# A change to a kernel

A Trainium2 kernel in Tile. Each change is traced through the code before it is run; then its result is given, and at the end why.

## The inputs

From the reference program:

~~~python
D_MODEL = 1024
BATCH = 1
SEQ = 1024
DEPTH = 1
PLE_DIM = 256
D_FF = 2816
SSM_GROUP_CH = 16
SSM_GROUPS = 32
D_SSM = SSM_GROUPS * SSM_GROUP_CH
SSM_STATE = 64
GMLP_HEADS = 8
GMLP_HEAD_DIM = 64
D_GMLP = GMLP_HEADS * GMLP_HEAD_DIM
CHUNK = 128
D_IN = D_SSM + 2 * D_GMLP + 2 * D_MODEL
LN_EPS = 1e-5
DEEPNORM_ALPHA = (2.0 * DEPTH) ** 0.25
DEEPNORM_BETA = (8.0 * DEPTH) ** -0.25
kernel_name = "hybrid_s5_gmlp_macaron_deepnorm"
_first_inputs = setup_inputs
_narrow_inputs = setup_inputs
~~~

The reference program's inputs, by name, type and shape:

~~~text
x: float32 [1, 1024, 1024]
p: float32 [1, 1, 1024, 256]
ffn1_w_in: float32 [1, 1024, 5632]
ffn1_w_out: float32 [1, 2816, 1024]
ln1_g: float32 [1, 1024]
ln1_b: float32 [1, 1024]
mix_w_in: float32 [1, 1024, 3584]
ssm_lambda_re: float32 [1, 32, 64]
ssm_lambda_im: float32 [1, 32, 64]
ssm_log_dt: float32 [1, 32]
ssm_b_re: float32 [1, 32, 64, 16]
ssm_b_im: float32 [1, 32, 64, 16]
ssm_c_re: float32 [1, 32, 16, 64]
ssm_c_im: float32 [1, 32, 16, 64]
ssm_d: float32 [1, 512]
ssm_glu_w: float32 [1, 512, 512]
ssm_glu_b: float32 [1, 512]
gmlp_ln_g: float32 [1, 512]
gmlp_ln_b: float32 [1, 512]
gmlp_w_s: float32 [1, 8, 128, 128]
gmlp_b_s: float32 [1, 8, 128]
up_a: float32 [1, 512, 1024]
up_b: float32 [1, 512, 1024]
mix_w_out: float32 [1, 1024, 1024]
ln2_g: float32 [1, 1024]
ln2_b: float32 [1, 1024]
ffn2_w_in: float32 [1, 1024, 5632]
ffn2_w_out: float32 [1, 2816, 1024]
ln3_g: float32 [1, 1024]
ln3_b: float32 [1, 1024]
ple_w_proj: float32 [1, 256, 1024]
ple_w_gate: float32 [1, 1024, 1024]
~~~

## The kernel

This version passes the check below. Parts that the changes do not touch are left out, as marked.

~~~python
import math
from contextlib import ExitStack
import concourse.bass as bass
import concourse.tile as tile
from concourse import mybir
from concourse.masks import make_identity
from concourse._compat import with_exitstack
F32 = mybir.dt.float32
F32R = mybir.dt.float32r
I32 = mybir.dt.int32
AF = mybir.ActivationFunctionType
ALU = mybir.AluOpType
PSUM = bass.MemoryType.PSUM
DRAM = bass.MemoryType.DRAM
P = 128
T = 1024
D = 1024
NT = T // P
# ... lines 19 to 24 stand in the diff
NS = 64
QS = 8
NCK = T // QS
DS = NG * CH
HEADS = 8
HD = 64
CHUNK = 128
# ... lines 32 to 37 stand in the diff
def hybrid_layer(ctx, tc, t, out):
    nc = tc.nc
    DVE, ACT, POOL, PE = nc.vector, nc.scalar, nc.gpsimd, nc.tensor
# ... lines 41 to 47 stand in the diff
    dram = ctx.enter_context(tc.tile_pool(name="dram", bufs=1, space=DRAM))
    def bank(name):
        return ps.tile([P, 512], F32, name=name, tag="mm")
    def tbank(name):
        return pst.tile([P, 512], F32, name=name, tag="tr")
# ... lines 53 to 58 stand in the diff
        unit_at[key] = len(units)
        units.append((key, pieces))
    def cols(w, c0, n):
        return w[:, c0:c0 + n].rearrange("(k p) c -> p k c", p=P)
    def ffn_units(nm, w_in, w_out):
        def io(f):
            add_unit((nm, "g", f), [(0, 1024, cols(w_in, f * P, P))])
            add_unit((nm, "u", f), [(0, 1024, cols(w_in, FF + f * P, P))])
        def oo(f):
            add_unit((nm, "o", f), [(0, 1024, w_out[f * P:(f + 1) * P, :])])
        for step in ffn_steps():
            if step[0] == "h":
                io(step[1])
            else:
                for f in step[1]:
# ... lines 74 to 80 stand in the diff
            if gi < len(groups) and f > groups[gi][-1]:
                steps.append(("o", groups[gi]))
                gi += 1
        while gi < len(groups):
            steps.append(("o", groups[gi]))
            gi += 1
        return steps
# ... lines 88 to 92 left out
    ffn_units("f1", w1i, w1o)
    for nm, c0 in (("zv", 2 * DS), ("za", 0), ("zu", DS)):
        for q in range(4):
            add_unit((nm, q), [(0, 1024, wm[q * 256:(q + 1) * 256, c0:c0 + 512].rearrange("(k p) c -> p k c", p=P))])
# ... lines 97 to 109 stand in the diff
            m = step[1]
            add_unit(("up", m), [(0, 512, cols(upa, m * P, P)), (512, 512, cols(upb, m * P, P))])
        else:
            for m in step[1]:
                add_unit(("mo", m), [(0, 1024, wmo[m * P:(m + 1) * P, :])])
    ffn_units("f2", w2i, w2o)
    for dh in range(2):
        for q in range(4):
# ... lines 118 to 139 stand in the diff
        hi, lo = made.pop(key)
        v = lambda a: a.rearrange("p (k c) -> p k c", c=inner)
        return v(hi), v(lo)
    ident = const.tile([P, P], F32, name="ident")
    make_identity(nc, ident)
    def load_ln(p, g, b, n, nm):
        gt = p.tile([P, n], F32, name=f"lng_{nm}", tag="lng")
        bt = p.tile([P, n], F32, name=f"lnb_{nm}", tag="lnb")
# ... lines 148 to 153 stand in the diff
        st = small.tile([P, 2, 6], F32, name=f"st_{nm}", tag="st")
        for i in range(nst):
            DVE.bn_stats(out=st[:, i, :], in_=y[:, i * 512:(i + 1) * 512])
# ... lines 157 to 176 stand in the diff
            for i in range(4):
                k = 4 * q + i
                PE.transpose(tb[:, i * P:(i + 1) * P], src[:, k * P:(k + 1) * P], ident)
# ... lines 180 to 191 stand in the diff
        for si, step in enumerate(steps):
            if step[0] == "h":
                f = step[1]
                wg, wu = unit((nm, "g", f), P), unit((nm, "u", f), P)
                gt = gp.tile([P, 2, T], F32R, name=f"g_{nm}_{f}", tag="g")
# ... lines 197 to 202 stand in the diff
                    sg = tmp.tile([P, 512], F32, name=f"sg_{nm}_{f}_{h}", tag="sg")
                    ACT.activation(out=sg, in_=pg, func=AF.Silu)
# ... lines 205 to 210 stand in the diff
                             after if si == len(steps) - 1 else None, f"{nm}_{fs[0]}")
                first = False
    def out_products(pairs, xa, first, after, nm):
        for tt in range(NT):
            ts_ = slice(tt * P, (tt + 1) * P)
            for dh in range(2):
                ds_ = slice(dh * 512, (dh + 1) * 512)
                po = bank(f"po_{nm}_{tt}_{dh}")
                three(po, [((g[:, 0, ts_], g[:, 1, ts_]), (w[0][:, 0, ds_], w[1][:, 0, ds_])) for g, w in pairs])
                if first:
                    DVE.scalar_tensor_tensor(out=xa[:, tt, ds_], in0=xa[:, tt, ds_], scalar=ALPHA, in1=po,
                                             op0=ALU.mult, op1=ALU.add)
                else:
# ... lines 224 to 266 stand in the diff
        wsn = wraw_p.tile([P, 1024], F32, name="wsn", tag="raw").rearrange("p (h s) -> p h s", s=CHUNK)
# ... lines 268 to 349 stand in the diff
    ab_stack = ExitStack()
    ab_p = ab_stack.enter_context(pool("ab", side="right"))
    yah = ab_p.tile([P, 4, T], F32R, name="yah")
    yal = ab_p.tile([P, 4, T], F32R, name="yal")
    ybh = ab_p.tile([P, 4, T], F32R, name="ybh")
    ybl = ab_p.tile([P, 4, T], F32R, name="ybl")
    for h in range(2):
        for j in range(4):
            tb = tbank(f"yb_{h}_{j}")
            for i in range(4):
                PE.transpose(tb[:, i * P:(i + 1) * P], u[:, 4 * h + i, j * P:(j + 1) * P], ident)
            hs = slice(h * 512, (h + 1) * 512)
# ... lines 362 to 372 stand in the diff
        steps = up_steps()
        for si, step in enumerate(steps):
            if step[0] == "h":
                m = step[1]
                w = unit(("up", m), P)
                mt = gp.tile([P, 2, T], F32R, name=f"mix_{m}", tag="g")
                mixed[m] = mt
                for h in range(2):
                    hs = slice(h * 512, (h + 1) * 512)
                    sg = tmp.tile([P, 2, 512], F32, name=f"sgm_{m}_{h}", tag="sg")
                    nc.sync.dma_start(out=sg, in_=sig_d[m, h])
                    pb, pa = bank(f"pub_{m}_{h}"), bank(f"pua_{m}_{h}")
                    three(pb, [((w[0][:, 4 + k, :], w[1][:, 4 + k, :]), (ybh[:, k, hs], ybl[:, k, hs])) for k in range(4)])
                    three(pa, [((w[0][:, k, :], w[1][:, k, :]), (yah[:, k, hs], yal[:, k, hs])) for k in range(4)])
                    DVE.tensor_tensor(out=sg[:, 1, :], in0=sg[:, 1, :], in1=pb, op=ALU.mult)
                    DVE.tensor_tensor(out=sg[:, 0, :], in0=sg[:, 0, :], in1=pa, op=ALU.mult)
                    DVE.tensor_tensor(out=sg[:, 0, :], in0=sg[:, 0, :], in1=sg[:, 1, :], op=ALU.add)
                    split(mt[:, 0, hs], mt[:, 1, hs], sg[:, 0, :])
            else:
                ms = step[1]
                last = si == len(steps) - 1
                if last:
                    ab_stack.close()
                    xt_p = ctx.enter_context(pool("xt2", side="right"))
                    xh = xt_p.tile([P, KD, T], F32R, name="xh2")
# ... lines 398 to 432 stand in the diff
                three(pp, [((pth[:, k, ts_], ptl[:, k, ts_]), (wp[0][:, k, :], wp[1][:, k, :])) for k in range(2)])
                sg = tmp.tile([P, 512], F32, name=f"ple_{dh}_{tt}", tag="sg")
                ACT.activation(out=sg, in_=pg, func=AF.Sigmoid)
# ... lines 436 to 445 stand in the diff
    with pool("sprm") as sp:
        w = sp.tile([P, 40, NP_], F32, name="sprm_w")
        used = [0]
        def new():
            used[0] += 1
            return w[:, used[0] - 1, :]
        def tt(op, a, b, o=None):
            o = new() if o is None else o
            DVE.tensor_tensor(out=o, in0=a, in1=b, op=op)
            return o
        def tsc(a, s1, op0, s2=None, op1=None, o=None):
            o = new() if o is None else o
            if op1 is None:
# ... lines 459 to 462 left out
        def stt(a, s, b, op0, op1, o=None):
            o = new() if o is None else o
            DVE.scalar_tensor_tensor(out=o, in0=a, scalar=s, in1=b, op0=op0, op1=op1)
            return o
        mul = lambda a, b, o=None: tt(ALU.mult, a, b, o)
        add = lambda a, b, o=None: tt(ALU.add, a, b, o)
        sub = lambda a, b, o=None: tt(ALU.subtract, a, b, o)
        lre, lim, ldt = new(), new(), new()
        nc.gpsimd.dma_start(out=lre, in_=t["ssm_lambda_re"][0].rearrange("(t a) p -> (a p) t", a=2),
                            allow_slow_non_contiguous=True)
        nc.gpsimd.dma_start(out=lim, in_=t["ssm_lambda_im"][0].rearrange("(t a) p -> (a p) t", a=2),
                            allow_slow_non_contiguous=True)
        ldt_v = t["ssm_log_dt"][0].rearrange("(t a) -> a t", a=2)
# ... lines 476 to 481 stand in the diff
            keep_ = used[0]
            res = new()
            x = tsc(x, -170.0, ALU.max, 170.0, ALU.min)
            n = rint(tsc(x, 1.4426950408889634, ALU.mult))
            r = stt(n, -0.693359375, x, ALU.mult, ALU.add)
            r = stt(n, 2.12194440e-4, r, ALU.mult, ALU.add, r)
            q = tsc(r, 1.0 / 5040, ALU.mult)
            for c in (1.0 / 720, 1.0 / 120, 1.0 / 24, 1.0 / 6, 0.5, 1.0):
                stt(q, c, r, ALU.add, ALU.mult, q)
            tsc(q, 1.0, ALU.add, o=q)
            n1 = rint(tsc(n, 0.5, ALU.mult))
            n2 = sub(n, n1)
            for m in (n1, n2):
                e = new()
                tsc(m, 127.0, ALU.add, 8388608.0, ALU.mult, e.bitcast(I32))
                mul(q, e, q)
# ... lines 498 to 501 left out
        mag = exp(mul(lre, dt))
        th = mul(lim, dt)
# ... lines 504 to 515 left out
        tsc(c_, 1.0, ALU.add, o=c_)
# ... lines 517 to 529 left out
        pr, pi = pw[:, 0], pw[:, 1]
# ... lines 531 to 537 left out
        while n < QS:
            shp = [P, NP_, n]
            x1, x2 = big[:, 0, :, 0:n], big[:, 1, :, 0:n]
# ... lines 541 to 550 left out
        m8 = keep("mag8", [P, NP_])
# ... lines 552 to 557 left out
        for lev in range(-3, 7):
# ... lines 559 to 562 left out
            else:
                mul(cr, cr, b1)
                mul(ci, ci, b2)
                sub(b1, b2, orr)
                stt(cr, 2.0, ci, ALU.mult, ALU.mult, oi)
            mul(orr, orr, b1)
            mul(oi, oi, b2)
            add(b1, b2, b1)
            tsc(b1, -0.5, ALU.mult, 1.5, ALU.add, b1)
            mul(orr, b1, orr)
            mul(oi, b1, oi)
            cr, ci = orr, oi
        nr = tsc(ar, -1.0, ALU.add)
        den = mul(lre, lre)
        d2 = mul(lim, lim)
        add(den, d2, den)
        DVE.reciprocal(out=den, in_=den)
        q1, q2 = mul(nr, lre), mul(ai, lim)
        add(q1, q2, q1)
        cfr = mul(q1, den, q1)
        q3 = mul(ai, lre, q2)
# ... lines 584 to 592 stand in the diff
        cfi_b = cfi.unsqueeze(2).to_broadcast(shp)
        mul(cfr_b, bl[:, 0], bb[:, 0])
        mul(cfi_b, bl[:, 1], bb[:, 1])
        sub(bb[:, 0], bb[:, 1], bb[:, 0])
        mul(cfr_b, bl[:, 1], bb[:, 1])
# ... lines 598 to 623 stand in the diff
    pw, bb, ct, rot, m8, dm = (par[k] for k in ("pw", "bb", "ct", "rot", "mag8", "dm"))
    wt = sp.tile([P, 2 * SL, 2, P], F32, name="ssm_wt")
    ca = sp.tile([P, 2, SL, 2, QS, CH], F32, name="ssm_ca")
    cbd = sp.tile([P, 2, SL, 2, CH], F32, name="ssm_cbd")
    dmat = sp.tile([P, QS, SG * CH], F32, name="ssm_dmat")
    for z in (wt, ca, cbd, dmat):
        POOL.memset(z, 0.0)
    for sl in range(NG // SG):
        t0 = sl * SL
        tsl = slice(t0, t0 + SL)
        def tmp(nm, n=SL * P):
            return sp.tile([P, n], F32, name=f"ssm_{nm}_{sl}", tag=nm)
        def cmul(eng, or_, oi, ar, ai, br, bi, x1, x2, conj=False):
            eng.tensor_tensor(out=x1, in0=ar, in1=br, op=ALU.mult)
            eng.tensor_tensor(out=x2, in0=ai, in1=bi, op=ALU.mult)
            eng.tensor_tensor(out=or_, in0=x1, in1=x2, op=ALU.add if conj else ALU.subtract)
            eng.tensor_tensor(out=x1, in0=ai, in1=br, op=ALU.mult)
            eng.tensor_tensor(out=x2, in0=ar, in1=bi, op=ALU.mult)
            eng.tensor_tensor(out=oi, in0=x1, in1=x2, op=ALU.subtract if conj else ALU.add)
        shp = [P, SL, QS, CH]
        v4 = lambda a: a.rearrange("p (t s i) -> p t s i", t=SL, i=CH)
        px1, px2 = tmp("px1"), tmp("px2")
# ... lines 646 to 648 left out
        pr, pi = pw[:, 0, tsl, 0:QS], pw[:, 1, tsl, 0:QS]
        cmul(POOL, v4(qm[:, 0, :]), v4(qm[:, 1, :]), bc_s(pr), bc_s(pi), bc_i(bb[:, 0, tsl, :]), bc_i(bb[:, 1, tsl, :]),
             v4(px1), v4(px2))
        tb = tbank(f"ssm_wt_{sl}")
        for ri in range(2):
# ... lines 654 to 657 left out
        for a in range(2):
            hs = slice(a * NS, (a + 1) * NS)
            ACT.copy(out=wt[:, :, a, hs], in_=tv[:, :, hs])
        pr, pi = pw[:, 0, tsl, 1:QS + 1], pw[:, 1, tsl, 1:QS + 1]
        for a in range(2):
            hp = slice(a * NS, (a + 1) * NS)
            ACT.copy(out=cbd[hp, 0, :, a, :], in_=ct[hp, 0, tsl, :])
            ACT.mul(out=cbd[hp, 1, :, a, :], in_=ct[hp, 1, tsl, :], mul=-1.0)
        ctr, cti = bc_i(ct[:, 0, tsl, :]), bc_i(ct[:, 1, tsl, :])
        POOL.tensor_tensor(out=v4(px1), in0=bc_s(pr), in1=ctr, op=ALU.mult)
        POOL.tensor_tensor(out=v4(px2), in0=bc_s(pi), in1=cti, op=ALU.mult)
        for a in range(2):
            hp = slice(a * NS, (a + 1) * NS)
            POOL.tensor_tensor(out=ca[hp, 0, :, a, :, :], in0=v4(px1)[hp], in1=v4(px2)[hp], op=ALU.subtract)
        POOL.tensor_tensor(out=v4(px1), in0=bc_s(pi), in1=ctr, op=ALU.mult)
        POOL.tensor_tensor(out=v4(px2), in0=bc_s(pr), in1=cti, op=ALU.mult)
        POOL.tensor_tensor(out=px1, in0=px1, in1=px2, op=ALU.add)
        for a in range(2):
            hp = slice(a * NS, (a + 1) * NS)
            ACT.mul(out=ca[hp, 1, :, a, :, :], in_=v4(px1)[hp], mul=-1.0)
        kb = tbank(f"ssm_k_{sl}")
        for tl in range(SL):
            o = kb[:, tl * 2 * CH:(tl + 1) * 2 * CH]
            for ri in range(2):
                PE.matmul(o, lhsT=qm[:, ri, tl * P:(tl + 1) * P], rhs=cbd[:, ri, tl].rearrange("p a i -> p (a i)"),
                          start=(ri == 0), stop=(ri == 1))
        kt = tmp("kt", SG * CH)
        ACT.copy(out=kt, in_=kb[:, 0:SG * CH])
# ... lines 686 to 692 stand in the diff
        er, ei = v3(e[:, 0, :]), v3(e[:, 1, :])
        for ri, o in ((0, er), (1, ei)):
            DVE.tensor_copy(out=o[:, :, 0:1], in_=rot[:, ri, 0, tsl].unsqueeze(2))
        n = 1
        for lev in range(7):
            s3 = [P, SL, n]
            rr = rot[:, 0, lev, tsl].unsqueeze(2).to_broadcast(s3)
            rim = rot[:, 1, lev, tsl].unsqueeze(2).to_broadcast(s3)
# ... lines 701 to 739 stand in the diff
        "ffn2_w_in", "ffn2_w_out", "ln3_g", "ln3_b", "ple_w_proj", "ple_w_gate"]
def kernel(**inputs):
    import numpy as _np
    import concourse.bacc as _bacc
    import concourse.tile as _tile
    from concourse import mybir as _mybir
    from concourse.bass_utils import run_bass_kernel_spmd as _run
    nc = _bacc.Bacc("TRN2", target_bir_lowering=False, num_devices=1)
    arrays, aps = {}, {}
    for name in _INS:
        a = _np.ascontiguousarray(inputs[name])
# ... lines 751 to 757 stand in the diff
~~~

## The check

Each version is built for the chip and then run in the instruction-level simulator with its race detector on. The run must end, and the outputs must be finite and agree with the reference within bounds. A version can fail by a data race, a semaphore race, a deadlock, NaN or inf, wrong values, a read of memory that it has not written, or a refusal by the build. The simulator fills memory that was never written with NaN and refuses most reads of bytes that still belong to an earlier tile. Tile gives a tile its slot at its first write; tiles of one tag take their slots in the order in which the code first writes them, while other ready work may be reordered; a deadlock over slots is found when the kernel is built.

## Change 1, to the kernel above

~~~diff
--- before.py
+++ after.py
@@ -19,6 +19,7 @@
 KD = D // P
 FF = 2816
 NF = FF // P
+LGRP = 4
 FGRP = 2
 NG = 32
 CH = 16
@@ -32,6 +33,7 @@
 EPS = 1e-5
 ALPHA = 2.0 ** 0.25
 WBUFS = 5
+RAWBUFS = 2
 AHEAD = 3
 MAGIC = 12582912.0
 @with_exitstack
@@ -41,7 +43,7 @@
     def pool(name, bufs=1, side="left", **kw):
         return tc.tile_pool(name=name, bufs=bufs, side=side, **kw)
     const = ctx.enter_context(pool("const"))
-    wraw_p = ctx.enter_context(pool("wraw", 2))
+    wraw_p = ctx.enter_context(pool("wraw", RAWBUFS))
     wsp_p = ctx.enter_context(pool("wsp", WBUFS))
     ps = ctx.enter_context(tc.tile_pool(name="ps", bufs=6, space=PSUM))
     pst = ctx.enter_context(tc.tile_pool(name="pst", bufs=2, space=PSUM))
@@ -53,6 +55,22 @@
     def split(hi, lo, src):
         ACT.copy(out=hi, in_=src)
         DVE.tensor_sub(out=lo, in0=src, in1=hi.bitcast(F32))
+    pe_us = [0.0]
+    put_off = []
+    def defer(us, key, fn):
+        put_off.append((pe_us[0] + us, key, fn))
+    def run_due(due):
+        i = 0
+        while i < len(put_off):
+            if due(put_off[i]):
+                put_off.pop(i)[2]()
+                i = 0
+            else:
+                i += 1
+    def tick():
+        run_due(lambda e: e[0] <= pe_us[0])
+    def need(*keys):
+        run_due(lambda e: e[1] in keys)
     units, unit_at = [], {}
     made = {}
     def add_unit(key, pieces):
@@ -74,7 +92,7 @@
                     oo(f)
     def ffn_steps():
         steps, done = [], 0
-        groups = [list(range(i, min(i + FGRP, NF))) for i in range(0, NF, FGRP)]
+        groups = [list(range(i, i + FGRP)) for i in range(0, NF - LGRP, FGRP)] + [list(range(NF - LGRP, NF))]
         gi = 0
         for f in range(NF):
             steps.append(("h", f))
@@ -97,13 +115,15 @@
     for m in range(KD):
         for nm, c0 in (("ga", 3 * DS), ("gb", 3 * DS + D)):
             add_unit((nm, m), [(0, 1024, cols(wm, c0 + m * P, P))])
+    for q in range(2):
+        add_unit(("gl", q), [(0, 1024, t["ssm_glu_w"][0][q * 256:(q + 1) * 256, :].rearrange("(k p) c -> p k c", p=P))])
     def up_steps():
         steps = []
         for m in range(KD):
             steps.append(("h", m))
-            if m >= 2 and m % 2 == 0:
+            if m in (2, 4):
                 steps.append(("o", [m - 2, m - 1]))
-        steps.append(("o", [KD - 2, KD - 1]))
+        steps.append(("o", list(range(4, KD))))
         return steps
     for step in up_steps():
         if step[0] == "h":
@@ -118,22 +138,28 @@
             add_unit(("pg", dh, q), [(0, 1024, wpg[q * 256:(q + 1) * 256, dh * 512:(dh + 1) * 512]
                                       .rearrange("(k p) c -> p k c", p=P))])
         add_unit(("pp", dh), [(0, 1024, wpp[:, dh * 512:(dh + 1) * 512].rearrange("(k p) c -> p k c", p=P))])
-    next_unit = [0]
-    def make_units(upto):
-        while next_unit[0] <= min(upto, len(units) - 1):
-            i = next_unit[0]
-            key, pieces = units[i]
+    loaded = []
+    def load_units(upto):
+        while len(loaded) <= min(upto, len(units) - 1):
+            i = len(loaded)
             raw = wraw_p.tile([P, 1024], F32, name=f"wr{i}", tag="raw")
-            for o, n, src in pieces:
+            for o, n, src in units[i][1]:
                 dst = raw[:, o:o + n]
                 if len(src.shape) == 3:
                     dst = dst.rearrange("p (k c) -> p k c", c=src.shape[2])
                 nc.sync.dma_start(out=dst, in_=src)
+            loaded.append(raw)
+    n_split = [0]
+    def make_units(upto):
+        while n_split[0] <= min(upto, len(units) - 1):
+            i = n_split[0]
+            load_units(i)
             hi = wsp_p.tile([P, 1024], F32R, name=f"wh{i}", tag="hi")
             lo = wsp_p.tile([P, 1024], F32R, name=f"wl{i}", tag="lo")
-            split(hi, lo, raw)
-            made[key] = (hi, lo)
-            next_unit[0] += 1
+            split(hi, lo, loaded[i])
+            made[units[i][0]] = (hi, lo)
+            n_split[0] += 1
+            load_units(i + RAWBUFS)
     def unit(key, inner):
         i = unit_at[key]
         make_units(i + AHEAD)
@@ -148,6 +174,7 @@
         nc.gpsimd.dma_start(out=gt, in_=g[0].partition_broadcast(P))
         nc.gpsimd.dma_start(out=bt, in_=b[0].partition_broadcast(P))
         return gt, bt
+    RS = POOL
     small = ctx.enter_context(pool("small", 3))
     def layer_norm(y, n, gb, nm):
         nst = n // 512
@@ -157,20 +184,17 @@
         mv = small.tile([P, 2], F32, name=f"mv_{nm}", tag="mv")
         DVE.bn_aggr(out=mv, in_=st[:, :nst, :].rearrange("p a b -> p (a b)"))
         r = small.tile([P, 4], F32, name=f"rs_{nm}", tag="rs")
-        v, h, yv, tt_ = r[:, 0:1], r[:, 1:2], r[:, 2:3], r[:, 3:4]
-        DVE.tensor_scalar(out=v, in0=mv[:, 1:2], scalar1=EPS, scalar2=None, op0=ALU.add)
-        DVE.tensor_scalar(out=h, in0=v, scalar1=-0.5, scalar2=None, op0=ALU.mult)
-        DVE.tensor_scalar(out=tt_.bitcast(I32), in0=v.bitcast(I32), scalar1=1, scalar2=None,
-                          op0=ALU.logical_shift_right)
-        DVE.tensor_scalar(out=yv.bitcast(I32), in0=tt_.bitcast(I32), scalar1=-1.0, scalar2=float(0x5F3759DF),
-                          op0=ALU.mult, op1=ALU.add)
-        for _ in range(4):
-            DVE.tensor_tensor(out=tt_, in0=yv, in1=yv, op=ALU.mult)
-            DVE.tensor_tensor(out=tt_, in0=tt_, in1=h, op=ALU.mult)
-            DVE.scalar_tensor_tensor(out=yv, in0=tt_, scalar=1.5, in1=yv, op0=ALU.add, op1=ALU.mult)
-        DVE.tensor_scalar(out=y, in0=y, scalar1=mv[:, 0:1], scalar2=yv, op0=ALU.subtract, op1=ALU.mult)
-        DVE.tensor_tensor(out=y, in0=y, in1=gb[0], op=ALU.mult)
-        DVE.tensor_tensor(out=y, in0=y, in1=gb[1], op=ALU.add)
+        h, rv, w = r[:, 0:1], r[:, 1:2], r[:, 2:3]
+        RS.tensor_scalar(out=h, in0=mv[:, 1:2], scalar1=EPS, scalar2=0.5, op0=ALU.add, op1=ALU.mult)
+        RS.tensor_scalar(out=rv.bitcast(I32), in0=h.bitcast(I32), scalar1=-0.5, scalar2=float(0x5F3759DF - (1 << 22) - (1 << 31)),
+                         op0=ALU.mult, op1=ALU.add)
+        for _ in range(3):
+            RS.tensor_tensor(out=w, in0=rv, in1=rv, op=ALU.mult)
+            RS.tensor_scalar(out=w, in0=w, scalar1=h, scalar2=-1.5, op0=ALU.mult, op1=ALU.add)
+            RS.tensor_tensor(out=rv, in0=w, in1=rv, op=ALU.mult)
+        DVE.scalar_tensor_tensor(out=y, in0=y, scalar=mv[:, 0:1], in1=gb[0], op0=ALU.subtract, op1=ALU.mult)
+        ACT.mul(out=y, in_=y, mul=rv)
+        POOL.tensor_tensor(out=y, in0=y, in1=gb[1], op=ALU.add)
     def to_T(src, xh, xl, tt, nm):
         for q in range(2):
             tb = tbank(f"xt_{nm}_{tt}_{q}")
@@ -180,12 +204,14 @@
             split(xh[:, 4 * q:4 * q + 4, tt * P:(tt + 1) * P], xl[:, 4 * q:4 * q + 4, tt * P:(tt + 1) * P],
                   tb.rearrange("p (k c) -> p k c", c=P))
     def three(acc, terms):
+        tick()
         n = len(terms)
+        pe_us[0] += 3 * n * 0.216
         for i, ((ah, al), (bh, bl)) in enumerate(terms):
             PE.matmul(acc, lhsT=ah, rhs=bh, start=(i == 0), stop=False)
             PE.matmul(acc, lhsT=ah, rhs=bl, start=False, stop=False)
             PE.matmul(acc, lhsT=al, rhs=bh, start=False, stop=(i == n - 1))
-    def ffn(nm, xh, xl, xa, gp, tmp, after):
+    def ffn(nm, xh, xl, xa, gp, tmp, after, hooks={}):
         g_t = {}
         first = True
         steps = ffn_steps()
@@ -197,6 +223,7 @@
                 g_t[f] = gt
                 for h in range(2):
                     hs = slice(h * 512, (h + 1) * 512)
+                    need(*[("x", i) for i in range(4 * h, 4 * h + 4)])
                     pg, pu = bank(f"pg_{nm}_{f}_{h}"), bank(f"pu_{nm}_{f}_{h}")
                     for acc, w in ((pg, wg), (pu, wu)):
                         three(acc, [((w[0][:, k, :], w[1][:, k, :]), (xh[:, k, hs], xl[:, k, hs])) for k in range(KD)])
@@ -205,6 +232,8 @@
                     gf = tmp.tile([P, 512], F32, name=f"gf_{nm}_{f}_{h}", tag="gf")
                     DVE.scalar_tensor_tensor(out=gf, in0=sg, scalar=0.5, in1=pu, op0=ALU.mult, op1=ALU.mult)
                     split(gt[:, 0, hs], gt[:, 1, hs], gf)
+                if f in hooks:
+                    hooks[f]()
             else:
                 fs = step[1]
                 out_products([(g_t.pop(f), unit((nm, "o", f), T)) for f in fs], xa, first,
@@ -224,43 +253,61 @@
                     DVE.tensor_tensor(out=xa[:, tt, ds_], in0=xa[:, tt, ds_], in1=po, op=ALU.add)
             if after is not None:
                 after(tt)
+    par = {}
     xt_stack = ExitStack()
     xt_p = xt_stack.enter_context(pool("xt1", side="right"))
     xh = xt_p.tile([P, KD, T], F32R, name="xh")
     xl = xt_p.tile([P, KD, T], F32R, name="xl")
     x1_d = dram.tile([NT, P, D], F32, name="x1_d")
-    with pool("xa1", side="right") as xa_p:
+    xa_stack = ExitStack()
+    if True:
+        xa_p = xa_stack.enter_context(pool("xa1", side="right"))
         xa = xa_p.tile([P, NT, D], F32, name="xa1")
         x_v = t["x"][0].rearrange("(n p) d -> n p d", p=P)
         for tt in range(NT):
             nc.sync.dma_start(out=xa[:, tt, :], in_=x_v[tt])
             if tt == 3:
-                make_units(1)
-        for tt in range(NT):
+                load_units(1)
+        for tt in range(4):
             to_T(xa[:, tt, :], xh, xl, tt, "x0")
-        with pool("g1", 3) as gp, pool("t1", 2) as tmp, pool("ln1") as lnp:
-            gb = load_ln(lnp, t["ln1_g"], t["ln1_b"], D, "1")
-            par = ssm_params(nc, tc, const, pool, t, ident, tbank)
+        make_units(1)
+        for tt in range(4, NT):
+            defer(3.0 + 2.0 * (tt - 4), ("x", tt), lambda tt=tt: to_T(xa[:, tt, :], xh, xl, tt, "x0"))
+        with pool("g1", 4) as gp, pool("t1", 2) as tmp, ExitStack() as late:
+            gb = []
+            prm = ssm_params(nc, const, pool, t, ident, tbank, par)
             def after1(tt):
                 layer_norm(xa[:, tt, :], D, gb, f"1_{tt}")
-                to_T(xa[:, tt, :], xh, xl, tt, "x1")
                 nc.gpsimd.dma_start(out=x1_d[tt], in_=xa[:, tt, :])
-            ffn("f1", xh, xl, xa, gp, tmp, after1)
+                defer(9.0, ("x", tt), lambda: to_T(xa[:, tt, :], xh, xl, tt, "x1"))
+            ffn("f1", xh, xl, xa, gp, tmp, after1,
+                {1: lambda: next(prm), 3: lambda: next(prm),
+                 6: lambda: gb.extend(load_ln(late.enter_context(pool("ln1")), t["ln1_g"], t["ln1_b"], D, "1"))})
     sig_d = dram.tile([KD, 2, P, 2, 512], F32, name="sig_d")
-    glu_w = t["ssm_glu_w"][0]
     slots_stack = ExitStack()
-    z16 = slots_stack.enter_context(pool("z16", 3))
+    z1 = slots_stack.enter_context(pool("z1"))
     def z_block(nm, lhs, evac):
         us = [unit((nm, q), 512) for q in range(4)]
         for tt in range(NT):
+            need(("x", tt))
             pz = bank(f"p{nm}_{tt}")
             three(pz, [((lhs(xh, k, tt), lhs(xl, k, tt)),
                         (us[k // 2][0][:, k % 2, :], us[k // 2][1][:, k % 2, :])) for k in range(KD)])
             evac(tt, pz)
     with ExitStack() as mx:
+        nat = lambda a, k, tt: a[:, k, tt * P:(tt + 1) * P]
+        strided = lambda a, k, s: a[:, k, :].rearrange("p (c s) -> p s c", s=QS)[:, s, :]
+        v = z1.tile([P, NT, 512], F32, name="v", tag="z")
+        def ev_v(tt, pz):
+            ACT.activation(out=v[:, tt, :], in_=pz, func=AF.Gelu_apprx_tanh)
+            layer_norm(v[:, tt, :], 512, gbv, f"v_{tt}")
+        with pool("lnv") as lnp:
+            gbv = load_ln(lnp, t["gmlp_ln_g"], t["gmlp_ln_b"], 512, "v")
+            z_block("zv", nat, ev_v)
+        xa_stack.close()
+        z2 = slots_stack.enter_context(pool("z2", 2))
         mp = mx.enter_context(pool("mp"))
         sigp = mx.enter_context(pool("sigp", 2))
-        gbv = load_ln(mp, t["gmlp_ln_g"], t["gmlp_ln_b"], 512, "v")
         wst = mp.tile([P, HEADS, CHUNK], F32, name="wst")
         bst = mp.tile([P, HEADS], F32, name="bst")
         nc.gpsimd.dma_start(out=bst, in_=t["gmlp_b_s"][0].rearrange("h t -> t h"), allow_slow_non_contiguous=True)
@@ -268,82 +315,84 @@
         nc.gpsimd.dma_start(out=wsn, in_=t["gmlp_w_s"][0].rearrange("h t s -> t h s"))
         POOL.affine_select(out=wsn, in_=wsn, pattern=[[0, HEADS], [-1, CHUNK]], compare_op=ALU.is_ge, fill=0.0,
                            base=0, channel_multiplier=1)
-        for q in range(2):
+        def ws_T(q):
             tb = tbank(f"ws_{q}")
             for i in range(4):
                 PE.transpose(tb[:, i * P:(i + 1) * P], wsn[:, 4 * q + i, :], ident)
             ACT.copy(out=wst[:, 4 * q:4 * q + 4, :], in_=tb.rearrange("p (h s) -> p h s", s=CHUNK))
-        nat = lambda a, k, tt: a[:, k, tt * P:(tt + 1) * P]
-        strided = lambda a, k, s: a[:, k, :].rearrange("p (c s) -> p s c", s=QS)[:, s, :]
-        v = z16.tile([P, NT, 512], F32, name="v", tag="z")
-        def ev_v(tt, pz):
-            ACT.activation(out=v[:, tt, :], in_=pz, func=AF.Gelu_apprx_tanh)
-            layer_norm(v[:, tt, :], 512, gbv, f"v_{tt}")
-        z_block("zv", nat, ev_v)
-        za = z16.tile([P, NG, QS, CH], F32, name="za", tag="z")
+        for q in range(2):
+            defer(8.0, ("ws", q), lambda q=q: ws_T(q))
+        za = z2.tile([P, NG, QS, CH], F32, name="za", tag="z")
         def ev_a(s, pz):
             ACT.copy(out=za[:, :, QS - 1 - s, :], in_=pz.rearrange("p (g i) -> p g i", i=CH))
         z_block("za", strided, ev_a)
-        xg = z16.tile([P, NG, NCK], F32, name="xg", tag="z")
-        for q in range(NG // 4):
+        xg = z2.tile([P, NG, NCK], F32, name="xg", tag="z")
+        def xg_T(q):
             tb = tbank(f"xg_{q}")
             for i in range(4):
                 PE.transpose(tb[:, i * P:(i + 1) * P], za[:, 4 * q + i, :, :].rearrange("p s i -> p (s i)"), ident)
             (ACT.copy if q % 2 else DVE.tensor_copy)(out=xg[:, 4 * q:4 * q + 4, :], in_=tb.rearrange("p (g c) -> p g c", c=NCK))
-        u = z16.tile([P, NT, 512], F32, name="u", tag="z")
+        for q in range(NG // 4):
+            defer(3.0, ("xg", q), lambda q=q: xg_T(q))
+        u = z2.tile([P, NT, 512], F32, name="u", tag="z")
         z_block("zu", nat, lambda tt, pz: ACT.activation(out=u[:, tt, :], in_=pz, func=AF.Gelu_apprx_tanh))
+        need(("ws", 0), ("ws", 1))
         for h in range(HEADS):
             pb = bank(f"pb_{h}")
             pbv = pb.rearrange("p (c d) -> p c d", d=HD)
             uh = u[:, :, h * HD:(h + 1) * HD]
             PE.matmul(pbv, lhsT=wst[:, h, :], rhs=v[:, :, h * HD:(h + 1) * HD], start=True, stop=True)
             DVE.scalar_tensor_tensor(out=uh, in0=pbv, scalar=bst[:, h:h + 1], in1=uh, op0=ALU.add, op1=ALU.mult)
-        y = z16.tile([P, QS, DS], F32, name="y", tag="z")
-        def gate(nm, gi, m):
-            w = unit((nm, m), P)
-            for h in range(2):
-                hs = slice(h * 512, (h + 1) * 512)
-                pg = bank(f"p{nm}_{m}_{h}")
-                three(pg, [((w[0][:, k, :], w[1][:, k, :]), (xh[:, k, hs], xl[:, k, hs])) for k in range(KD)])
-                sg = sigp.tile([P, 512], F32, name=f"sg_{nm}_{m}_{h}", tag="sig")
-                ACT.activation(out=sg, in_=pg, func=AF.Sigmoid)
-                nc.scalar.dma_start(out=sig_d[m, h, :, gi, :], in_=sg)
-        with pool("ssm") as sp:
-            slices = ssm_slices(nc, sp, bank, tbank, par, ident, xg, y)
-            for m in range(KD):
-                gate("ga", 0, m)
-                next(slices)
-                if m < 6:
-                    gate("gb", 1, m)
-            for _ in slices:
-                pass
-        ygt = z16.tile([P, 4, T], F32, name="ygt", tag="z")
-        glp = mx.enter_context(pool("glp"))
-        for s in range(QS):
-            ACT.activation(out=y[:, s, :], in_=y[:, s, :], func=AF.Gelu_apprx_tanh)
-        for j in range(4):
-            for q in range(2):
-                tb = tbank(f"yt_{j}_{q}")
-                for i in range(4):
-                    PE.transpose(tb[:, i * P:(i + 1) * P], y[:, 4 * q + i, j * P:(j + 1) * P], ident)
-                dst = ygt[:, j, :].rearrange("p (c s) -> p s c", s=QS)[:, 4 * q:4 * q + 4, :]
-                (ACT.copy if q else DVE.tensor_copy)(out=dst, in_=tb.rearrange("p (s c) -> p s c", c=NCK))
-        gw = glp.tile([P, 4, DS], F32, name="gw")
-        nc.sync.dma_start(out=gw, in_=glu_w.rearrange("(k p) c -> p k c", p=P))
-        gate("gb", 1, 6)
-        gate("gb", 1, 7)
+        y = z1.tile([P, QS, DS], F32, name="y", tag="z")
+        def gate(m, gi, h):
+            nm = ("ga", "gb")[gi]
+            if h == 0:
+                gate_w[0] = unit((nm, m), P)
+            w = gate_w[0]
+            hs = slice(h * 512, (h + 1) * 512)
+            pg = bank(f"p{nm}_{m}_{h}")
+            three(pg, [((w[0][:, k, :], w[1][:, k, :]), (xh[:, k, hs], xl[:, k, hs])) for k in range(KD)])
+            sg = sigp.tile([P, 512], F32, name=f"sg_{nm}_{m}_{h}", tag="sig")
+            ACT.activation(out=sg, in_=pg, func=AF.Sigmoid)
+            nc.scalar.dma_start(out=sig_d[m, h, :, gi, :], in_=sg)
+        gate_w = [None]
+        need(*[("xg", q) for q in range(NG // 4)])
+        ssm_stack = ExitStack()
+        slices = ssm_slices(nc, ssm_stack.enter_context(pool("ssm")), bank, tbank, par, ident, xg, y, defer, need)
+        n_slices = 8
+        yg = {}
+        def y_T(j, q):
+            tb = tbank(f"yt_{j}_{q}")
+            for i in range(4):
+                PE.transpose(tb[:, i * P:(i + 1) * P], y[:, 4 * q + i, j * P:(j + 1) * P], ident)
+            v_ = lambda a: a[:, j, :].rearrange("p (c s) -> p s c", s=QS)[:, 4 * q:4 * q + 4, :]
+            split(v_(yg["h"]), v_(yg["l"]), tb.rearrange("p (s c) -> p s c", c=NCK))
+        for i in range(4 * KD):
+            if i % 3 == 0 and i // 3 <= n_slices:
+                if next(slices, None) is None:
+                    ssm_stack.close()
+                    glp = mx.enter_context(pool("glp"))
+                    for s in range(QS):
+                        ACT.activation(out=y[:, s, :], in_=y[:, s, :], func=AF.Gelu_apprx_tanh)
+                    yg["h"] = z2.tile([P, 4, T], F32R, name="ygh", tag="z")
+                    yg["l"] = glp.tile([P, 4, T], F32R, name="ygl")
+                    for j in range(8):
+                        defer(9.0 + j, ("y", j), lambda j=j: y_T(j // 2, j % 2))
+            gate(i // 4, (i // 2) % 2, i % 2)
+        need(*[("y", j) for j in range(8)])
+        wgl = [unit(("gl", q), DS) for q in range(2)]
+        ya = z1.tile([P, 4, T], F32, name="ya", tag="z")
         for h in range(2):
             hs = slice(h * 512, (h + 1) * 512)
-            sgs = []
             for j in range(4):
                 pg = bank(f"pglu_{h}_{j}")
-                for k in range(4):
-                    PE.matmul(pg, lhsT=gw[:, k, j * P:(j + 1) * P], rhs=ygt[:, k, hs], start=(k == 0), stop=(k == 3))
-                sg = glp.tile([P, 512], F32, name=f"glu_{h}_{j}", tag=f"glu{j}")
+                js = slice(j * P, (j + 1) * P)
+                three(pg, [((wgl[k // 2][0][:, k % 2, js], wgl[k // 2][1][:, k % 2, js]),
+                            (yg["h"][:, k, hs], yg["l"][:, k, hs])) for k in range(4)])
+                sg = glp.tile([P, 512], F32, name=f"glu_{h}_{j}", tag=f"glu{j % 2}")
                 ACT.activation(out=sg, in_=pg, func=AF.Sigmoid, bias=par["glu_b"][:, j:j + 1])
-                sgs.append(sg)
-            for j in range(4):
-                DVE.tensor_tensor(out=ygt[:, j, hs], in0=ygt[:, j, hs], in1=sgs[j], op=ALU.mult)
+                POOL.tensor_tensor(out=ya[:, j, hs], in0=yg["h"][:, j, hs].bitcast(F32), in1=yg["l"][:, j, hs].bitcast(F32), op=ALU.add)
+                DVE.tensor_tensor(out=ya[:, j, hs], in0=ya[:, j, hs], in1=sg, op=ALU.mult)
     xt_stack.close()
     xa_p = ctx.enter_context(pool("xa2", side="right"))
     xa = xa_p.tile([P, NT, D], F32, name="xa2")
@@ -362,11 +411,11 @@
             split(ybh[:, j, hs], ybl[:, j, hs], tb)
         for j in range(4):
             hs = slice(h * 512, (h + 1) * 512)
-            split(yah[:, j, hs], yal[:, j, hs], ygt[:, j, hs])
+            split(yah[:, j, hs], yal[:, j, hs], ya[:, j, hs])
     slots_stack.close()
     for tt in range(NT):
         nc.gpsimd.dma_start(out=xa[:, tt, :], in_=x1_d[tt])
-    with pool("mx", 3) as gp, pool("t3", 2) as tmp, pool("ln2") as lnp:
+    with pool("mx", 4) as gp, pool("t3", 2) as tmp, pool("ln2") as lnp:
         gb = load_ln(lnp, t["ln2_g"], t["ln2_b"], D, "2")
         mixed = {}
         first = True
@@ -398,35 +447,39 @@
                     xl = xt_p.tile([P, KD, T], F32R, name="xl2")
                 def after2(tt):
                     layer_norm(xa[:, tt, :], D, gb, f"2_{tt}")
-                    to_T(xa[:, tt, :], xh, xl, tt, "x2")
+                    defer(9.0, ("x", tt), lambda: to_T(xa[:, tt, :], xh, xl, tt, "x2"))
                 out_products([(mixed.pop(m), unit(("mo", m), T)) for m in ms], xa, first, after2 if last else None,
                              f"mo_{ms[0]}")
                 first = False
-    with pool("g2", 3) as gp, pool("t2", 2) as tmp, pool("ln3") as lnp:
+    with pool("g2", 4) as gp, pool("t2", 2) as tmp, pool("ln3") as lnp:
         gb = load_ln(lnp, t["ln3_g"], t["ln3_b"], D, "3")
         def after3(tt):
             layer_norm(xa[:, tt, :], D, gb, f"3_{tt}")
-            to_T(xa[:, tt, :], xh, xl, tt, "x3")
+            defer(9.0, ("x", tt), lambda: to_T(xa[:, tt, :], xh, xl, tt, "x3"))
         ffn("f2", xh, xl, xa, gp, tmp, after3)
     with pool("pl") as pp_, pool("plt", 3) as tmp:
         pr = pp_.tile([P, NT, 256], F32, name="pr")
         nc.sync.dma_start(out=pr, in_=t["p"][0, 0].rearrange("(n p) d -> p n d", p=P))
         pth = pp_.tile([P, 2, T], F32R, name="pth")
         ptl = pp_.tile([P, 2, T], F32R, name="ptl")
+        def p_T(k, q):
+            tb = tbank(f"pt_{k}_{q}")
+            for i in range(4):
+                PE.transpose(tb[:, i * P:(i + 1) * P], pr[:, 4 * q + i, k * P:(k + 1) * P], ident)
+            split(pth[:, k, q * 512:(q + 1) * 512], ptl[:, k, q * 512:(q + 1) * 512], tb)
         for k in range(2):
             for q in range(2):
-                tb = tbank(f"pt_{k}_{q}")
-                for i in range(4):
-                    PE.transpose(tb[:, i * P:(i + 1) * P], pr[:, 4 * q + i, k * P:(k + 1) * P], ident)
-                split(pth[:, k, q * 512:(q + 1) * 512], ptl[:, k, q * 512:(q + 1) * 512], tb)
+                defer(4.0, ("p", k, q), lambda k=k, q=q: p_T(k, q))
         for dh in range(2):
             ds_ = slice(dh * 512, (dh + 1) * 512)
             us = [unit(("pg", dh, q), 512) for q in range(4)]
             for tt in range(NT):
                 ts_ = slice(tt * P, (tt + 1) * P)
+                need(("x", tt))
                 pg = bank(f"ppg_{dh}_{tt}")
                 three(pg, [((xh[:, k, ts_], xl[:, k, ts_]),
                             (us[k // 2][0][:, k % 2, :], us[k // 2][1][:, k % 2, :])) for k in range(KD)])
+                need(("p", 0, tt // 4), ("p", 1, tt // 4))
                 if tt == 0:
                     wp = unit(("pp", dh), 512)
                 pp = bank(f"ppp_{dh}_{tt}")
@@ -436,10 +489,9 @@
                 DVE.tensor_tensor(out=sg, in0=sg, in1=pp, op=ALU.mult)
                 DVE.tensor_tensor(out=sg, in0=sg, in1=xa[:, tt, ds_], op=ALU.add)
                 nc.scalar.dma_start(out=out[0, ts_, ds_], in_=sg)
-def ssm_params(nc, tc, const, pool, t, ident, tbank):
+def ssm_params(nc, const, pool, t, ident, tbank, par):
     DVE, ACT, POOL, PE = nc.vector, nc.scalar, nc.gpsimd, nc.tensor
     NP_ = NG // 2
-    par = {}
     def keep(nm, shape):
         par[nm] = const.tile(shape, F32, name=f"par_{nm}")
         return par[nm]
@@ -476,6 +528,20 @@
         for a in range(2):
             nc.gpsimd.dma_start(out=ldt[a * NS:(a + 1) * NS, :], in_=ldt_v[a].partition_broadcast(NS),
                                 allow_slow_non_contiguous=True)
+        bl = sp.tile([P, 2, NP_, CH], F32, name="sprm_b")
+        for i, nm in enumerate(("ssm_b_re", "ssm_b_im")):
+            nc.gpsimd.dma_start(out=bl[:, i], in_=t[nm][0].rearrange("(t a) p i -> (a p) t i", a=2))
+        cl = sp.tile([P, 2, 4, 2, NS], F32, name="sprm_c")
+        for i, nm in enumerate(("ssm_c_re", "ssm_c_im")):
+            for dup in range(2):
+                nc.gpsimd.dma_start(out=cl[:, i, :, dup, :], in_=t[nm][0].rearrange("(q g) i p -> (g i) q p", q=4))
+        dm = keep("dm", [CH, NG, CH])
+        nc.gpsimd.dma_start(out=dm.rearrange("p g i -> p (g i)"), in_=t["ssm_d"][0].partition_broadcast(CH))
+        POOL.affine_select(out=dm, in_=dm, pattern=[[0, NG], [1, CH]], compare_op=ALU.is_equal, fill=0.0, base=0,
+                           channel_multiplier=-1)
+        gb = keep("glu_b", [P, 4])
+        nc.gpsimd.dma_start(out=gb, in_=t["ssm_glu_b"][0].rearrange("(j p) -> p j", p=P), allow_slow_non_contiguous=True)
+        yield
         def rint(a, o=None):
             return tsc(a, MAGIC, ALU.add, -MAGIC, ALU.add, o)
         def exp(x):
@@ -584,9 +650,6 @@
         q4 = mul(nr, lim, d2)
         sub(q3, q4, q3)
         cfi = mul(q3, den, q3)
-        bl = sp.tile([P, 2, NP_, CH], F32, name="sprm_b")
-        for i, nm in enumerate(("ssm_b_re", "ssm_b_im")):
-            nc.gpsimd.dma_start(out=bl[:, i], in_=t[nm][0].rearrange("(t a) p i -> (a p) t i", a=2))
         bb = keep("bb", [P, 2, NP_, CH])
         shp = [P, NP_, CH]
         cfr_b = cfr.unsqueeze(2).to_broadcast(shp)
@@ -598,26 +661,16 @@
         mul(cfi_b, bl[:, 0], bl[:, 0])
         add(bb[:, 1], bl[:, 0], bb[:, 1])
         ct = keep("ct", [P, 2, NP_, CH])
-        for i, nm in enumerate(("ssm_c_re", "ssm_c_im")):
-            cv = t[nm][0].rearrange("g i p -> (g i) p")
+        for i in range(2):
             tb = tbank(f"ct_{i}")
             for q in range(4):
-                cl = sp.tile([P, 2, NS], F32, name=f"sprm_c{i}{q}", tag="cl")
-                for dup in range(2):
-                    nc.gpsimd.dma_start(out=cl[:, dup, :], in_=cv[q * P:(q + 1) * P, :])
-                PE.transpose(tb[:, q * P:(q + 1) * P], cl.rearrange("p a b -> p (a b)"), ident)
+                PE.transpose(tb[:, q * P:(q + 1) * P], cl[:, i, q].rearrange("p a b -> p (a b)"), ident)
             tv = tb.rearrange("p (t a i) -> p t a i", a=2, i=CH)
             for a in range(2):
                 hp = slice(a * NS, (a + 1) * NS)
                 DVE.tensor_copy(out=ct[hp, i], in_=tv[hp, :, a, :])
-        dm = keep("dm", [CH, NG, CH])
-        nc.gpsimd.dma_start(out=dm.rearrange("p g i -> p (g i)"), in_=t["ssm_d"][0].partition_broadcast(CH))
-        POOL.affine_select(out=dm, in_=dm, pattern=[[0, NG], [1, CH]], compare_op=ALU.is_equal, fill=0.0, base=0,
-                           channel_multiplier=-1)
-        gb = keep("glu_b", [P, 4])
-        nc.gpsimd.dma_start(out=gb, in_=t["ssm_glu_b"][0].rearrange("(j p) -> p j", p=P), allow_slow_non_contiguous=True)
-    return par
-def ssm_slices(nc, sp, bank, tbank, par, ident, xg, y):
+    yield
+def ssm_slices(nc, sp, bank, tbank, par, ident, xg, y, defer, need):
     DVE, ACT, POOL, PE = nc.vector, nc.scalar, nc.gpsimd, nc.tensor
     SL = 2
     SG = 2 * SL
@@ -686,7 +739,7 @@
         DVE.tensor_tensor(out=kt[0:CH, :], in0=kt[0:CH, :],
                           in1=dm[:, sl * SG:(sl + 1) * SG, :].rearrange("p g i -> p (g i)"), op=ALU.add)
         for s in range(QS):
-            nc.gpsimd.dma_start(out=dmat[CH * (QS - 1 - s):P, s, :], in_=kt[0:CH * (s + 1), :])
+            nc.sync.dma_start(out=dmat[CH * (QS - 1 - s):P, s, :], in_=kt[0:CH * (s + 1), :])
         e = sp.tile([P, 2, SL * P], F32, name=f"ssm_e_{sl}", tag="e")
         x1, x2 = tmp("x1"), tmp("x2")
         v3 = lambda a: a.rearrange("p (t c) -> p t c", c=P)
@@ -701,39 +754,45 @@
             cmul(DVE, er[:, :, n:2 * n], ei[:, :, n:2 * n], er[:, :, 0:n], ei[:, :, 0:n], rr, rim,
                  v3(x1)[:, :, 0:n], v3(x2)[:, :, 0:n])
             n *= 2
-        pb = bank(f"ssm_b_{sl}")
-        for j in range(2 * SL):
-            tl = j % SL
-            for a in range(2):
-                PE.matmul(pb[:, j * P:(j + 1) * P], lhsT=wt[:, j, a, :], rhs=xg[:, sl * SG + 2 * tl + a, :],
-                          start=(a == 0), stop=(a == 1))
-        bm = sp.tile([P, 2, SL * P], F32, name=f"ssm_bm_{sl}", tag="bm")
-        n = SL * P
-        cmul(DVE, bm[:, 0, :], bm[:, 1, :], pb[:, 0:n], pb[:, n:2 * n], e[:, 0, :], e[:, 1, :], x1, x2, conj=True)
-        gm = sp.tile([P, 2, SL * P], F32, name=f"ssm_gm_{sl}", tag="gm")
-        for ri in range(2):
+        def states(sl=sl, t0=t0, tmp=tmp, e=e, er=er, ei=ei, x1=x1, x2=x2):
+            pb = bank(f"ssm_b_{sl}")
+            for j in range(2 * SL):
+                tl = j % SL
+                for a in range(2):
+                    PE.matmul(pb[:, j * P:(j + 1) * P], lhsT=wt[:, j, a, :], rhs=xg[:, sl * SG + 2 * tl + a, :],
+                              start=(a == 0), stop=(a == 1))
+            bm = sp.tile([P, 2, SL * P], F32, name=f"ssm_bm_{sl}", tag="bm")
+            n = SL * P
+            cmul(DVE, bm[:, 0, :], bm[:, 1, :], pb[:, 0:n], pb[:, n:2 * n], e[:, 0, :], e[:, 1, :], x1, x2, conj=True)
+            gm = sp.tile([P, 2, SL * P], F32, name=f"ssm_gm_{sl}", tag="gm")
+            for ri in range(2):
+                for tl in range(SL):
+                    cs = slice(tl * P, (tl + 1) * P)
+                    DVE.tensor_tensor_scan(out=gm[:, ri, cs], data0=m8[:, t0 + tl:t0 + tl + 1].to_broadcast([P, P]),
+                                           data1=bm[:, ri, cs], initial=0.0, op0=ALU.mult, op1=ALU.add)
+            hm = sp.tile([P, 2, SL, P], F32, name=f"ssm_h_{sl}", tag="bm")
+            DVE.memset(hm[:, :, :, 0:1], 0.0)
+            c1 = slice(0, P - 1)
+            cmul(DVE, hm[:, 0, :, 1:P], hm[:, 1, :, 1:P], v3(gm[:, 0, :])[:, :, c1], v3(gm[:, 1, :])[:, :, c1],
+                 er[:, :, c1], ei[:, :, c1], v3(x1)[:, :, c1], v3(x2)[:, :, c1])
+            defer(6.0, ("ssm", sl), lambda: outputs(hm))
+        def outputs(hm, sl=sl):
+            py = bank(f"ssm_y_{sl}")
             for tl in range(SL):
-                cs = slice(tl * P, (tl + 1) * P)
-                DVE.tensor_tensor_scan(out=gm[:, ri, cs], data0=m8[:, t0 + tl:t0 + tl + 1].to_broadcast([P, P]),
-                                       data1=bm[:, ri, cs], initial=0.0, op0=ALU.mult, op1=ALU.add)
-        hm = sp.tile([P, 2, SL, P], F32, name=f"ssm_h_{sl}", tag="bm")
-        DVE.memset(hm[:, :, :, 0:1], 0.0)
-        c1 = slice(0, P - 1)
-        cmul(DVE, hm[:, 0, :, 1:P], hm[:, 1, :, 1:P], v3(gm[:, 0, :])[:, :, c1], v3(gm[:, 1, :])[:, :, c1],
-             er[:, :, c1], ei[:, :, c1], v3(x1)[:, :, c1], v3(x2)[:, :, c1])
-        py = bank(f"ssm_y_{sl}")
-        for tl in range(SL):
-            o = py[:, tl * 2 * P:(tl + 1) * 2 * P]
-            for ri in range(2):
-                PE.matmul(o, lhsT=hm[:, ri, tl, :], rhs=ca[:, ri, tl].rearrange("p a s i -> p (a s i)"),
-                          start=(ri == 0), stop=False)
-            for a in range(2):
-                gl = 2 * tl + a
-                PE.matmul(o[:, a * P:(a + 1) * P].rearrange("p (s i) -> p s i", i=CH), lhsT=xg[:, sl * SG + gl, :],
-                          rhs=dmat[:, :, gl * CH:(gl + 1) * CH], start=False, stop=(a == 1))
-        ACT.copy(out=y[:, :, sl * SG * CH:(sl + 1) * SG * CH].rearrange("p s (g i) -> p g s i", i=CH),
-                 in_=py.rearrange("p (g s i) -> p g s i", s=QS, i=CH))
+                o = py[:, tl * 2 * P:(tl + 1) * 2 * P]
+                for ri in range(2):
+                    PE.matmul(o, lhsT=hm[:, ri, tl, :], rhs=ca[:, ri, tl].rearrange("p a s i -> p (a s i)"),
+                              start=(ri == 0), stop=False)
+                for a in range(2):
+                    gl = 2 * tl + a
+                    PE.matmul(o[:, a * P:(a + 1) * P].rearrange("p (s i) -> p s i", i=CH), lhsT=xg[:, sl * SG + gl, :],
+                              rhs=dmat[:, :, gl * CH:(gl + 1) * CH], start=False, stop=(a == 1))
+            ACT.copy(out=y[:, :, sl * SG * CH:(sl + 1) * SG * CH].rearrange("p s (g i) -> p g s i", i=CH),
+                     in_=py.rearrange("p (g s i) -> p g s i", s=QS, i=CH))
+        defer(2.0, ("ssm_b", sl), states)
         yield sl
+        need(("ssm_b", sl))
+        need(("ssm", sl))
 _INS = ["x", "p", "ffn1_w_in", "ffn1_w_out", "ln1_g", "ln1_b", "mix_w_in", "ssm_lambda_re", "ssm_lambda_im",
         "ssm_log_dt", "ssm_b_re", "ssm_b_im", "ssm_c_re", "ssm_c_im", "ssm_d", "ssm_glu_w", "ssm_glu_b",
         "gmlp_ln_g", "gmlp_ln_b", "gmlp_w_s", "gmlp_b_s", "up_a", "up_b", "mix_w_out", "ln2_g", "ln2_b",
@@ -751,7 +810,7 @@
         arrays[f"in_{name}_dram"] = a
         aps[name] = nc.dram_tensor(f"in_{name}_dram", a.shape, _mybir.dt.from_np(a.dtype), kind="ExternalInput").ap()
     out = nc.dram_tensor("out_0_dram", (1, T, D), F32, kind="ExternalOutput").ap()
-    with _tile.TileContext(nc) as tc:
+    with _tile.TileContext(nc) as tc, tc.manual_schedule(engines={nc.tensor.engine}):
         hybrid_layer(tc, aps, out)
     r = _run(nc, [arrays], core_ids=[0])
     return r.results[0]["out_0_dram"]
~~~

### Trace

1. The hunks in order.
- `LGRP = 4`, `RAWBUFS = 2`: constants; `wraw` keeps 2 slots of tag "raw".
- `defer`/`tick`/`need`: emission of closures is postponed at trace time.
- `ffn_steps`: last group has 4 members; units ("gl",0..1) are added; `up_steps` ends with [4..7].
- `load_units`/`make_units`: raw loads are emitted RAWBUFS units ahead of the split; tag "raw".
- `layer_norm`: rsqrt on POOL, then DVE, ACT, POOL on `y`.
- `three` calls `tick()`; `ffn` gets `need` and `hooks`.
- FFN1: `xa_stack`, `g1` 4 slots, `ln1` opened late, `ssm_params` a generator, `to_T` deferred.
- Mixer: `z16` becomes `z1` (1 slot) and `z2` (2 slots); `ws_T`, `xg_T`, `y_T` deferred; `wsn` still has tag "raw"; GLU goes through `three`; new `ya`.
- `mx`, `g2` 4 slots; `to_T` and `p_T` deferred.
- `ssm_params`: loads moved ahead of a `yield`, `cl` one tile.
- `ssm_slices`: `states` and `outputs` deferred; `dmat` DMA on sync.
- `tc.manual_schedule(engines={nc.tensor.engine})`.

2. FFN groups. NF = 22. Groups are [0,1] … [16,17], then [18,19,20,21]. A group is emitted after the first f above its last member: at h2, tag "g" holds 0,1,2, then o[0,1] frees two. At the end h18 is followed by o[16,17], then h19, h20, h21: 18..21 live, 4 slots of `g1`. That fits. `up_steps`: h0,h1,h2,o[0,1],h3,h4,o[2,3],h5,h6,h7,o[4..7] peaks at 4 with `mx` at 4.

3. Tags "hi"/"lo", WBUFS = 5, AHEAD = 3. Asking for unit i splits up to i+3. In the last group the first "o" unit j makes j..j+3, the fourth makes up to j+6. Split j+4 takes the fifth slot; j+5 and j+6 must wait until j and j+1 are released by `out_products`. Those splits run on ACT and DVE, which are not under the manual schedule and can be reordered. `z_block` in the passing version has this four-unit pattern, but that does not close it alone; what closes it is that PE work of the group needs only j..j+3, all of which hold slots.

4. Tag "raw" without `wsn`. `make_units` at i: `load_units(i)`, `split(hi, lo, loaded[i])`, `load_units(i + RAWBUFS)`. After split 0, raws 1 and 2 are written; raw 2 takes the slot of raw 0, whose readers are already emitted. After split n the two slots belong to raws n+1 and n+2, both unread so far. This is exact with no spare slot.

5. Where does `wsn` fall? `wsn = wraw_p.tile([P, 1024], F32, name="wsn", tag="raw")`, written by `nc.gpsimd.dma_start(out=wsn, ...)` after `z_block("zv", ...)`. Call zv0 = unit j; then za0..3 = j+4..j+7, zu0..3 = j+8..j+11. `unit(("zv",3))` runs `make_units(j+6)`, so splits reach j+6 and loads reach j+8. First-write order in the tag: raw j+7, raw j+8, `wsn`, raw j+9. `wsn` needs raw j+7 released, that is split j+7.
 Split j+7 is emitted at `unit(("za",0))`. It needs a hi/lo slot: j+7 takes the slot of j+2 (zv2), freed when the zv matmuls end. Those do not depend on `wsn`, so `wsn` gets the slot of raw j+7.

6. Who frees `wsn`? Its only readers after `affine_select` are the transposes in `ws_T`, now `defer(8.0, ("ws", q), ...)`. `z_block("za")` first builds `us` (splits to j+10, loads to j+12), then loops. Each `three` has n = 8 and adds 3·8·0.216 = 5.184. `tick()` at s=0 sees +0, at s=1 +5.184, at s=2 +10.368 ≥ 8. So `ws_T(0)`, `ws_T(1)` are emitted on PE after the za matmuls of s=0 and s=1.
 Those matmuls need za0..3 = j+4..j+7. j+4 takes the fifth hi slot, j+5..j+7 the slots of zv0..2. None needs a raw slot after `wsn`. Raw j+9 takes the slot of raw j+8 after split j+8, which uses the hi slot of j+3 (zv3, free). Split j+9 needs the slot of j+4, free when za ends. Raw j+10 takes `wsn`'s slot or that of j+9. PE reaches `ws_T` without j+9 or later, so no cycle forms through PE. The sync queue holds only raw loads in this stretch. The suspected deadlock does not close into a cycle.

7. `z1` and `z2`. z2: `za`, `xg`, `u`, `ygh` over 2 slots. `xg_T` is deferred by 3.0 inside `z_block("zu")`: emitted at tt=1's tick, after `three` of tt=0 and its `ACT.activation(out=u[:, 0, :])`. So the code first writes `u`, then `xg`. Order of first writes: `za`, `u`, `xg`. `u` takes the second slot. `xg` then needs a slot: `za` is released only after all `xg_T` transposes read it.
 Run it: `xg_T(0)` transposes read za groups 0..3 into tbank, copy to `xg` waits on a slot. `xg_T(1)` takes the second `pst` bank; its copy waits too. `xg_T(2)` needs a "tr" bank, and both are held by unread tiles. So `za` is never fully read.
 Check the timing: at the defer pe_us = p; due p+3.0. zu tt=0: `need(("x",0))` matches nothing, `tick()` sees p < p+3, adds 5.184, and `evac` writes `u`. tt=1: `tick()` fires all eight. The order holds.
 Could `u` be released instead? `u` is read by the `yb` transposes after the mixer block, and on PE those follow `xg_T` in program order; also tt=1's matmuls sit behind the eight `xg_T` groups under the manual PE order. So `u` is not freed first.
 Here `xg` comes third while both `za` and `u` are live. The cycle: copy into `xg` waits for a z2 slot, `za`'s release waits for `xg_T(2..7)`, which wait for "tr" banks, which wait for the copies into `xg`. Without the manual order, `u` still lives until `yb_*`, placed after `ab_p` opens; `xg_T` banks share tag "tr" and are first written before the `yb` banks, so `u` cannot be released by reordering either. The cycle is closed on every schedule.

8. Rsqrt. h = v/2, so bits(h) = bits(v) − 2^23; −0.5·bits(h) = −bits(v)/2 + 2^22; adding magic − 2^22 − 2^31 gives the seed with the sign bit set as an int32. Each iteration w = h·r² − 1.5, r = w·r flips the sign: three flips from negative give positive. Accuracy from about 3.5% after three steps reaches fp32 level. POOL operands are all SBUF tiles of `small`, which is legal.

9. Other places. `gb` is filled at hook f=6, before `after1`. `next(prm)` twice matches the two yields. `cl[:, i, q]` gives (dup, p) = 128 columns, as before. z1: `v` is read by head matmuls before `y`; `y_T` is forced by `need` before `ya`. `wt`, `ca`, `dmat` are guarded by `need(("ssm_b", sl))`, `need(("ssm", sl))` before the next slice. Pool open/close order and the SBUF total depend on allocator lines that are not printed; `g1` grows 8 KiB and `xa1` now lives through zv, so a space refusal is possible but cannot be summed.

10. Weighing. The z2 cycle of step 7 is certain from the printed lines: `u` is written before `xg`, with `za` unreleased and only two "tr" banks. A slot deadlock is found at build. A space or pool-order refusal could come earlier but is only possible. The forecast is a deadlock.

Verdict before the run: it deadlocks (chance of passing: 6 in 100).

### Result

The version deadlocked.

~~~text
DeadlockException: Deadlock detected!
Tile ssm_e_1_6295 (needed by I-6298, InstTensorCopy from kernel.py::748) is waiting for a slot of tag 'e' of pool 'ssm' (bufs=1); all of that tag's slots are held by ssm_e_0_6068.
Tile ssm_px2_2_6472 (needed by I-6475, InstTensorTensor from kernel.py::691) is waiting for a slot of tag 'px2' of pool 'ssm' (bufs=1); all of that tag's slots are held by ssm_px2_1_6251.
Tile ssm_px1_2_6471 (needed by I-6474, InstTensorTensor from kernel.py::690) is waiting for a slot of tag 'px1' of pool 'ssm' (bufs=1); all of that tag's slots are held by ssm_px1_1_6250.
Tile ssm_q_1_6252 (needed by I-6255, InstTensorTensor from kernel.py::692) is waiting for a slot of tag 'q' of pool 'ssm' (bufs=1); all of that tag's slots are held by ssm_q_0_6025.
Tile xg_5705 (needed by I-5763, InstTensorCopy from kernel.py::334) is waiting for a slot of tag 'z' of pool 'z2' (bufs=2); all of that tag's slots are held by u_5706, za_5460.
Tile xg_2_5770 (needed by I-5771, InstMatmult from kernel.py::333) is waiting for a slot of tag 'tr' of pool 'pst' (bufs=2); all of that tag's slots are held by xg_0_5758, xg_1_5764.
Tile wr81_5723 (needed by I-5724, InstDMACopy from kernel.py::150) is waiting for a slot of tag 'raw' of pool 'wraw' (bufs=2); all of that tag's slots are held by wr79_5711, wr80_5717.
Tile wh79_5719 (needed by I-5721, InstTensorCopy from kernel.py::56) is waiting for a slot of tag 'hi' of pool 'wsp' (bufs=5); all of that tag's slots are held by wh74_5467, wh75_5473, wh76_5479, wh77_5707, wh78_5713.
If the tiles on a line above must be live at the same time, raise bufs= for their tag or give some of them another tag.
  line 813, in kernel: with _tile.TileContext(nc) as tc, tc.manual_schedule(engines={nc.tensor.engine}):
~~~

## Trying a fix

Step 7 found this: xg_5705 waits while u_5706 and za_5460 hold both 'z' slots of z2, and xg_2_5770 waits because xg_0_5758 and xg_1_5764 hold both 'tr' banks. The repair must emit every xg_T before the first write of u.

~~~diff
--- before.py
+++ after.py
@@ -336,5 +336,8 @@
             defer(3.0, ("xg", q), lambda q=q: xg_T(q))
         u = z2.tile([P, NT, 512], F32, name="u", tag="z")
-        z_block("zu", nat, lambda tt, pz: ACT.activation(out=u[:, tt, :], in_=pz, func=AF.Gelu_apprx_tanh))
+        def ev_u(tt, pz):
+            need(*[("xg", q) for q in range(NG // 4)])
+            ACT.activation(out=u[:, tt, :], in_=pz, func=AF.Gelu_apprx_tanh)
+        z_block("zu", nat, ev_u)
         need(("ws", 0), ("ws", 1))
         for h in range(HEADS):
~~~

The first ev_u emits all eight xg_T behind the tt=0 matmuls and before u is written. First writes then run za, xg, u: xg takes the free slot, the copies free the 'tr' banks, and za's release serves u. Only one of six ps banks waits meanwhile. No tile grows. The ssm, raw and hi lines of the message should follow from this cycle; a second fault hidden later, in numbers or a race, is the main risk. Chance of passing: 77 in 100.

The patched version passed the check.

The run confirms that with `xg` written before `u` the version builds and agrees with the reference; the patched version was not run on a chip. "must emit every xg_T before the first write of u" is too strong: the first `xg_T` there would give the same slot order. The patch removes the cycle and keeps the PE order: the eight `xg_T` still stand between the matmuls of `tt=0` and those of `tt=1`.

## Why change 1 failed

Tile gives a slot at the first write, in code order within a tag, and not at the tile() call. The change let `tick()` decide when `xg` is first written, while `u` was still written at once by its evacuation. Before the change `z16` had 3 slots, and the `xg` transposes and copies stood in the code ahead of `z_block("zu", ...)`, so `u` never came between `za` and `xg`.

On a chip. The build stops while the instructions are being ordered, so no program exists and nothing reaches a chip.

The trace in hindsight. Step 7 decided it and holds. Steps 5 and 6 cleared the `wsn` raw-slot suspicion; the patched version keeps those lines and passes, so the clearance stands, and the waits on "raw" and "hi" were downstream. Step 3 took ACT and DVE to be free to reorder; the call names only `nc.tensor.engine`, and the passing run agrees with it without testing it alone. Step 9 left space and pool order open on unprinted lines; the patched version holds the same tiles and builds, which settles that doubt.

To carry over. When a change defers the emission of a tile's writes or shrinks a shared tag's slots, list the tag's tiles in order of first write, not of the tile() call. Check that each newcomer's slot can be freed without its own writes or the PSUM banks that feed them.
